# A change to a kernel

A Trainium2 kernel in raw Bass. Each change is traced through the code before it is run; then its result is given, and at the end why.

## The inputs

From the reference program:

~~~python
D_MODEL = 2048
BATCH = 1
SEQ = 128
DEPTH = 4
DEC_BATCH = 1
DEC_SEQ = 256
PAST_LEN = 128
GRID_W = 64
N_MIXERS = 3
N_A = (DEPTH + 2) // 3
N_B = (DEPTH + 1) // 3
N_C = DEPTH // 3
NORM_EPS = 1e-6
MLA_HEADS = 16
QK_NOPE = 128
QK_ROPE = 64
V_HEAD = 128
KV_LORA = 512
MLA_WIDTH = MLA_HEADS * V_HEAD
MLA_NQ = MLA_HEADS * (QK_NOPE + QK_ROPE)
MLA_IN = MLA_NQ + KV_LORA + QK_ROPE + MLA_WIDTH
ROPE_BASE = 10000.0
Q_BLOCK = 128
S5_WIDTH = D_MODEL
S5_GROUP = 16
S5_GROUPS = S5_WIDTH // S5_GROUP
S5_STATE = 64
DT_MIN = 1e-3
DT_MAX = 1e-1
GLA_HEADS = 4
GLA_DK = D_MODEL // 2 // GLA_HEADS
GLA_DV = D_MODEL // GLA_HEADS
GATE_RANK = 16
GATE_NORM = 16.0
GLA_CHUNK = 64
GLA_NK = GLA_HEADS * GLA_DK
GLA_NV = GLA_HEADS * GLA_DV
GLA_IN = 2 * GLA_NK + 2 * GLA_NV + 2 * GATE_RANK
kernel_name = "hybrid_diffusion_mla_s5_gla_step"
~~~

The reference program's inputs, by name, type and shape:

~~~text
x_prompt: float32 [1, 128, 2048]
x_sample: float32 [1, 256, 2048]
cache_mla_ckv: float32 [1, 2, 128, 512]
cache_mla_krope: float32 [1, 2, 128, 64]
state_s5: float32 [1, 1, 2, 128, 64, 2]
state_gla: float32 [1, 1, 2, 4, 256, 512]
c: float32 [1, 2048]
c_ctx: float32 [2048]
ada_w: float32 [4, 2048, 6144]
ada_b: float32 [4, 6144]
norm_pre: float32 [4, 2048]
norm_post: float32 [4, 2048]
mla_w_in: float32 [2, 2048, 5696]
mla_kv_norm: float32 [2, 512]
mla_w_ukv: float32 [2, 512, 4096]
mla_w_out: float32 [2, 2048, 2048]
s5_w_in: float32 [1, 2048, 4096]
s5_a_re: float32 [1, 2, 128, 64]
s5_a_im: float32 [1, 2, 128, 64]
s5_log_dt: float32 [1, 2, 128]
s5_b_re: float32 [1, 2, 128, 64, 16]
s5_b_im: float32 [1, 2, 128, 64, 16]
s5_c_re: float32 [1, 2, 128, 16, 64]
s5_c_im: float32 [1, 2, 128, 16, 64]
s5_d: float32 [1, 2048]
s5_w_glu: float32 [1, 2048, 2048]
s5_b_glu: float32 [1, 2048]
s5_w_out: float32 [1, 2048, 2048]
gla_w_in: float32 [1, 2048, 6176]
gla_w_g2: float32 [1, 2, 16, 1024]
gla_b_g: float32 [1, 2, 1024]
gla_norm: float32 [1, 512]
gla_w_out: float32 [1, 2048, 2048]
~~~

## The kernel

This version passes the check below. Parts that the changes do not touch are left out, as marked.

~~~python
from contextlib import ExitStack
import numpy as np
import concourse.bass as bass
from concourse import mybir
ALU = mybir.AluOpType
ACT = mybir.ActivationFunctionType
AX = mybir.AxisListType
F32 = mybir.dt.float32
U32 = mybir.dt.uint32
F32R = mybir.dt.float32r
P = 128
D = 2048
KT = D // P
CTX, LAT, PAST = 128, 256, 128
TOK = CTX + LAT
NT = TOK // P
# ... lines 17 to 20 left out
GC = 512
HEADS, NOPE, ROPE, VH, LORA = 16, 128, 64, 128, 512
NQ = HEADS * (NOPE + ROPE)
KEYS = CTX + LAT + PAST
SM_SCALE = float(NOPE + ROPE) ** -0.5
ROPE_BASE, GRID_W = 10000.0, 64
SG, SC, SN, ST = 128, 16, 64, 8
SCH = TOK // ST
SCX = CTX // ST
GH, GDK, GDV, GRANK, GCH = 4, 256, 512, 16, 64
# ... lines 31 to 38 left out
HB, SLICE = 16, 752
X_BACK = (8, 10, 12)
def shape_constants():
# ... lines 42 to 49 left out
    for r in range(P):
# ... lines 51 to 53 left out
        first = d % half < half // 2
# ... lines 55 to 63 left out
def layer_jobs(layers):
    jobs = []
    for l in layers:
        jobs += {
            0: [(f"q{l}", 8, 384), (f"ckv{l}", 1, GC), (f"krope{l}", 1, ROPE), (f"gate{l}", 4, GC), (f"ukv{l}", 2, GC),
                (f"out{l}", 4, GC)],
            1: [(f"{name}{l}", 4, GC) for name in ("u", "gate", "glu", "out")],
            2: [(f"glr{l}", 1, 2 * GRANK)] + [(f"{name}{l}", n, GC) for name, n in GLA_ORDER] + [(f"out{l}", 4, GC)],
        }[l % 3]
    return jobs
def banks_used(name):
    if name[:3] in ("ckv", "out") or name[0] == "v" or (name[0] == "q" and name[1:].isdigit()):
        return NT
    if name[:3] == "glr" or name[:5] == "krope":
        return 1
# ... lines 79 to 88 stand in the diff
def ada_after(layers):
    return {("q0", g): ADA_START + g for g in range(ADA_TENSOR - ADA_START)}
def summed_sets(layers):
    def chunks(name, first, end):
        per = chunks_of(name)
        return [(name, n // per, n % per) for n in range(first, end)]
# ... lines 95 to 137 left out
def build(nc, ins, outs, consts, layers=range(DEPTH)):
    ctx = ExitStack()
    with ctx:
# ... lines 141 to 145 left out
        with nc.sbuf_tensor("w_hi", [P, 2, 4, GC], F32R) as w_hi, nc.sbuf_tensor("w_lo", [P, 2, 4, GC], F32R) as w_lo:
# ... lines 147 to 156 left out
        with nc.sbuf_tensor("hT_lo", [P, KT, TOK], F32R) as hT_lo, nc.sbuf_tensor("hT_hi", [P, KT, TOK], F32R) as hT_hi:
            pass
        scratch = sb("scratch", [P, 2 * KT * TOK])
        h32 = scratch[:, 0:KT * TOK].rearrange("p (a b) -> p a b", a=KT)
# ... lines 161 to 164 left out
        SETS = summed_sets(layers)
# ... lines 166 to 170 left out
        def nth(l):
            return sum(1 for m in layers if m < l and m % 3 == l % 3)
        def view(at, *shape):
            n = int(np.prod(shape))
            assert at + n <= ARENA, (at, shape)
            v = arena[:, at:at + n]
            if len(shape) == 2:
                return v.rearrange("p (a b) -> p a b", a=shape[0])
            if len(shape) == 3:
                return v.rearrange("p (a b c) -> p a b c", a=shape[0], b=shape[1])
            if len(shape) == 5:
                return v.rearrange("p (a b c d e) -> p a b c d e", a=shape[0], b=shape[1], c=shape[2], d=shape[3])
            if len(shape) == 4:
                return v.rearrange("p (a b c d) -> p a b c d", a=shape[0], b=shape[1], c=shape[2])
            return v
        banks = [ctx.enter_context(nc.psum_tensor(f"bank{i}", [P, 512], F32)) for i in range(8)]
# ... lines 187 to 191 left out
        ada_turned = sem("ada_turned")
        silu_in = sem("silu_in")
        hi_ready = sem("hi_ready")
        lo_ready = sem("lo_ready")
        chunk_used = sem("chunk_used")
        h_ready = sem("h_ready")
        h_hi_ready = sem("h_hi_ready")
        sums_ready = sem("sums_ready")
        bank_taken = [sem(f"bank_taken{m}") for m in range(4)]
# ... lines 201 to 218 left out
        def chunk(name, g, s):
            return DENSE[name, g, s]
        def taken_before(name, g, m):
            return sum(m in banks_of(*k) for k in groups_[:groups_.index((name, g))])
# ... lines 223 to 225 left out
        def chunk_summed(eng, n):
            name, g, s = dense[n]
            if not banks_used(name):
                eng.wait_ge(kv_ready, 4 * sum(not banks_used(k[0]) for k in dense[:n + 1]))
            elif s == chunks_of(name) - 1:
                eng.wait_ge(sums_ready, SUMS[name, g] + banks_used(name))
            else:
                eng.wait_ge(chunk_used, sum(k[2] < chunks_of(k[0]) - 1 and banks_used(k[0]) > 0 for k in dense[:n + 1]))
        def raw_of(name, g, s):
            return raw[:, RING[name, g, s] % 4, :, :]
        def all_tiles(slot, cols):
            return slot.rearrange("p k n -> p (k n)")[:, 0:KT * cols].rearrange("p (k n) -> p k n", n=cols)
        def load_chunk(sp, name, g, s, src, cols):
            r = RING[name, g, s]
            if r >= 4:
# ... lines 241 to 245 left out
                else:
                    sp.wait_ge(lo_ready, chunk(before, n, q) + 1)
# ... lines 248 to 262 left out
        def load_job(sp, name, groups, weight, col0, cols=GC):
            load_parts(sp, name, weight, col0, cols, 0, 4 * groups)
        def load_parts(sp, name, weight, col0, cols, first, end):
            wv = weight.rearrange("(s k p) n -> s p k n", k=4, p=P)
# ... lines 267 to 302 stand in the diff
                        bank_wait(m)
                if ahead:
                    ahead(s)
                if (name, g) in ADA_AFTER:
                    pe_ada_part(pe, ADA_AFTER[name, g], s)
                if between:
                    between(s)
        def glr_sums(pe, l):
            name, width = f"glr{l}", 2 * GRANK
            pe.wait_ge(lo_ready, chunk(name, 0, 0) + 1)
            slot = chunk(name, 0, 0) % 2
            hi, lo = (all_tiles(w[:, slot, :, :], width) for w in (w_hi, w_lo))
            pe.wait_ge(bank_taken[3], taken_before(name, 0, 3))
            first_banks(l)(3)
            for q in range(4):
                pe.wait_ge(h_lo_ready, h_quarter(f"norm{l}", q))
# ... lines 319 to 325 left out
        def set_taken(f):
            return ADA_TENSOR + len(ADA_READ) + 2 * f + 1
# ... lines 328 to 339 left out
        def pe_ada_turn(pe, a):
            pe.wait_ge(ada_copied, a + 1)
            if a - 1 in ADA_READ:
                pe.wait_ge(ada_turned, a + ada_reads(a))
# ... lines 344 to 346 left out
            mm.then_inc(ada_turned, 1)
        def pe_ada_take(pe, f):
            groups, _, places = SETS[f]
            pe.wait_ge(ada_summed, sums_before(groups[-1]) + 33)
            pe.wait_ge(ada_turned, set_taken(f) - 1)
# ... lines 352 to 355 left out
            mm.then_inc(ada_turned, 1)
# ... lines 357 to 362 left out
        def dve_ada_step(a, k):
            s, f = k // 4, SET_OF[a]
            first = a == SETS[f][0][0]
            if k % 4 == 0:
                chunk_landed(nc.vector, "ada", a, s)
            if k == 0 and first:
                nc.vector.wait_ge(ada_turned, set_taken(f) - 1)
# ... lines 370 to 375 left out
            for o in (2 * (k % 4), 2 * (k % 4) + 1):
                kk, c = ((0, 0), (1, 0), (0, 1), (2, 0), (1, 1), (3, 0), (2, 1), (3, 1))[o]
# ... lines 378 to 380 left out
                got = raw_of("ada", a, s)[:, kk, :]
# ... lines 382 to 395 left out
        def pool_silu(pool, r):
            c0, c1, _, _ = SETS[[f for f in SILU_PLACED if SILU_PLACED[f] == r][0]][2]
            to = view(c0, 2, c1 - c0)[:, :, 0:GC]
            for q in range(4):
                nc.gpsimd.dma_start(to[32 * q:32 * q + 32, :, :],
                                    silu_dram[:, q * GC:(q + 1) * GC].unsqueeze(0).broadcast_to([32, 2, GC])).then_inc(silu_in, 16)
# ... lines 402 to 405 left out
        def x_free(eng, l):
            if parked(l) == 1:
                eng.wait_ge(norm_turned, KT)
# ... lines 409 to 416 left out
        def dve_ada(last, parts):
            nc.vector.wait_ge(ada_turned, last + 1 + ada_reads(last))
            for l, j0, j1 in parts:
                tt = dve_ada_add(l, j0, j1, j0)
            tt.then_inc(ada_turned, 1)
        def dve_ada_add(l, j0, j1, at):
            bias = vecs[:, 2 + l // 2, (l % 2) * 64 + j0:(l % 2) * 64 + j1]
            got = banks[5][:, 2 * at:2 * (at + j1 - j0)].rearrange("p (j c) -> p j c", c=2)
            return nc.vector.tensor_tensor(mod[:, l, j0:j1, :], got, bias.unsqueeze(2).broadcast_to([P, j1 - j0, 2]), ALU.add)
        jobs = layer_jobs(layers)
        def split_chunk(eng, name, g, s):
            cols = [j[2] for j in jobs if j[0] == name][0]
            n = chunk(name, g, s)
            raw_ = raw_of(name, g, s)
            if cols == 384:
                parts = [(slice(0, 256), 0, NOPE), (slice(256, 384), NOPE, NOPE + ROPE)]
                src = raw_[:, :, 0:cols].rearrange("p k (h n) -> p k h n", h=2)
                pick = lambda to, out, a, b: (to[:, n % 2, :, out].rearrange("p k (h n) -> p k h n", h=2), src[:, :, :, a:b])
            elif cols == ROPE:
                parts = [(slice(d * ROPE, (d + 1) * ROPE), 0, ROPE) for d in range(2)]
                pick = lambda to, out, a, b: (all_tiles(to[:, n % 2, :, :], P)[:, :, out], all_tiles(raw_, ROPE)[:, :, a:b])
            elif cols == 2 * GRANK:
                parts = [(slice(0, cols), 0, cols)]
                pick = lambda to, out, a, b: (all_tiles(to[:, n % 2, :, :], cols), all_tiles(raw_, cols))
            else:
                parts = [(slice(0, cols), 0, cols)]
                pick = lambda to, out, a, b: (to[:, n % 2, :, out], raw_[:, :, a:b])
            if eng == "act":
                chunk_landed(nc.scalar, name, g, s)
                if n >= 2:
                    chunk_summed(nc.scalar, n - 2)
                for part in parts:
                    dst, src_ = pick(w_hi, *part)
                    nc.scalar.activation(dst, src_, ACT.Copy)
                nc.scalar.drain().then_inc(hi_ready, 1)
            elif eng == "pool":
                nc.gpsimd.wait_ge(hi_ready, n + 1)
                nc.gpsimd.wait_ge(lo_ready, n)
                for part in parts:
                    dst, src_ = pick(w_lo, *part)
                    nc.gpsimd.tensor_tensor(dst, src_, pick(w_hi, *part)[0], ALU.subtract).then_inc(lo_ready, 1)
            else:
                nc.vector.wait_ge(hi_ready, n + 1)
                if by_pool(n - 1):
                    nc.vector.wait_ge(lo_ready, n)
                for part in parts:
                    dst, src_ = pick(w_lo, *part)
                    nc.vector.tensor_tensor(dst, src_, pick(w_hi, *part)[0], ALU.subtract)
                nc.vector.drain().then_inc(lo_ready, 1)
        def by_pool(n):
            name, g, s = dense[n] if n >= 0 else ("", 0, 0)
            first, end = {"gate0": (3, 10), "out0": (3, 16), "glu1": (2, 16), "out1": (3, 16), "out2": (4, 16)}.get(name, (99, 99))
            return first <= 4 * g + s < end
        def pool_splits(name, first, end):
            for n in range(first, end):
                split_chunk("pool", name, n // 4, n % 4)
        def split_next(eng, name, g):
            n = chunk(name, g, chunks_of(name) - 1) + 1 if name else 0
# ... lines 475 to 480 stand in the diff
                for s in range(1, chunks_of(name) + 1):
                    if ahead:
                        ahead(g, s)
                    steps = SUM_STEPS.get((name, g, s - 1), []) if eng == "dve" else []
# ... lines 485 to 491 stand in the diff
                            split_chunk(eng, name, g, s)
                    else:
                        split_next(eng, name, g)
                    if s == 1 and eng == "act" and (name, g - 1) in ADA_AFTER:
                        act_ada(ADA_AFTER[name, g - 1])
                    for a, k in steps[early:]:
                        dve_ada_step(a, k)
                    if between:
                        between(g, s)
                if write:
                    write(g)
            if eng == "act" and (name, groups - 1) in ADA_AFTER:
                act_ada(ADA_AFTER[name, groups - 1])
        def bank_ready(eng, name, g, m):
            eng.wait_ge(sums_ready, SUMS[name, g] + m + 1)
        def bank_free(eng, m):
            eng.drain().then_inc(bank_taken[m], 1)
        h_splits = {"act": 0, "dve": 0}
        h_lo_ready = sem("h_lo_ready")
        H_SETS = [f"{kind}{l}" for l in layers for kind in (("norm", "y", "mix") if l % 3 == 1 else ("norm", "mix"))]
        def h_quarter(name, q):
            return 4 * H_SETS.index(name) + q + 1
        def split_h(eng, quarters=range(4), h32=h32):
            for q in quarters:
                k = slice(4 * q, 4 * q + 4)
                h_splits[eng] += 1
                if eng == "act":
                    nc.scalar.activation(hT_hi[:, k, :], h32[:, k, :], ACT.Copy)
                    nc.scalar.drain().then_inc(h_hi_ready, 1)
                else:
                    nc.vector.wait_ge(h_hi_ready, h_splits[eng])
                    nc.vector.tensor_tensor(hT_lo[:, k, :], h32[:, k, :], hT_hi[:, k, :], ALU.subtract).then_inc(h_lo_ready, 1)
        def act_copy(out, in_):
            return nc.scalar.activation(out, in_, ACT.Copy)
# ... lines 526 to 530 left out
        def vec(name, at=0, n=16):
            tile_, col = VEC[name]
            return vecs[:, tile_, col + at:col + at + n]
        from_layer = {l: {} for l in range(DEPTH)}
        qn = view(0, HEADS, TOK)
        qr = view(6144, HEADS // 2, TOK)
# ... lines 537 to 544 stand in the diff
        sin_t = view(tmp0 + 5376, LAT)
        swap_t = view(tmp0 + 5632, P)
        krT = view(tmp0 + 5760, KEYS)
        rope_tmp = view(tmp0 + 6272, 2, LAT)
# ... lines 549 to 555 stand in the diff
        G_small = view(12544, 2, KT)
        gate_rows = view(14656, P)[0:2 * KT, :]
        gates_dram = nc.dram_tensor("gates_dram", (DEPTH, 2, D), F32, kind="Internal").ap()
        p_sb = view(tmp0 + 4096, 2, 3, LAT + PAST)
        pT = view(tmp0 + 6400, 4, LAT)
# ... lines 561 to 583 left out
        ckv_hi_ready = sem("ckv_hi_ready")
        ckv_lo_ready = sem("ckv_lo_ready")
# ... lines 586 to 594 left out
        exps_ready = sem("exps_ready")
# ... lines 596 to 624 left out
        def turned_latents(k):
            return banks[k % 8][:, CTX:TOK]
        def pe_norm(pe, l):
            def turn(k, t):
                return nc.tensor.matmul(turned_tile(k, t), x[:, t, k * P:(k + 1) * P], root_diag[:, t, :],
                                        start=True, stop=True, skip_group_check=True)
            for t in range(NT):
                pe.wait_ge(diag_ready, NT * (parked(l) - 1) + t + 1)
# ... lines 633 to 639 stand in the diff
                        turn(m + 8, t)
                else:
                    for k in range(8):
# ... lines 643 to 645 left out
            for k in range(8, KT):
# ... lines 647 to 653 left out
        def gates_turned_at(l):
            return banks[3 if l % 3 == 2 else 6][0:2 * KT, 0:P]
        def pe_turn_gates(pe, l):
            if l % 3 == 2:
                pe.wait_ge(bank_taken[3], taken_before(f"out{l}", 1, 3))
            pe.wait_ge(gates_ready, 2 * parked(l) - 1)
            nc.tensor.transpose(gates_turned_at(l), G_small.rearrange("p c k -> p (c k)"), ident[:, :]).then_inc(gates_turned, 1)
        def pe_out(pe, l):
# ... lines 662 to 678 stand in the diff
                    if (g, s) == (4, 0):
                        pe_ada_turn(pe, 11)
                    if (g, s) == (8, 0):
# ... lines 682 to 684 left out
            def between(g):
                return (lambda s: pe_s5_between(pe, 4 * g + s)) if l == 0 else None
            for g in range(8):
                group_sums(pe, f"q{l}", g, [P] * 3, bank_wait=first_banks(l) if g == 0 else None, between=between(g), ahead=ahead(g),
                           inputs=f"norm{l}" if g == 0 else None)
# ... lines 690 to 700 left out
        def pe_keys(pe, l, n):
            base = nth(l)
            if 4 <= n < 8:
                kt = n - 4
                pe.wait_ge(kv_normed, base + 1)
                if kt >= 2:
                    pe.wait_ge(kv_turned_copied, 4 * base + kt - 1)
# ... lines 708 to 710 left out
            elif n == 8:
                pe.wait_ge(kv_turned_copied, 4 * base + 3)
                nc.tensor.transpose(banks[6][:, TOK:KEYS], kr_sb[:, 3, :], ident[:, :])
                nc.tensor.transpose(banks[6][:, 0:ROPE], krT[0:ROPE, 0:CTX], ident[0:ROPE, 0:ROPE]).then_inc(kr_turned, 1)
            elif 9 <= n < 14:
                i = n - 9
                if i == 0:
                    pe.wait_ge(kv_turned_copied, 4 * base + 4)
                elif i == 1:
                    pe.wait_ge(kr_taken, base + 1)
                else:
                    pe.wait_ge(rotated_taken, 5 * base + i - 1)
# ... lines 723 to 726 left out
        def act_keys(act, l, n):
            if n == 0:
                for t in range(NT):
                    nc.scalar.activation(qn_junk, ckv_sb[:, t, :], ACT.Square, accum_out=ss[:, t:t + 1])
                    nc.scalar.drain()
                nc.scalar.activation(rs, ss, ACT.Sqrt, scale=1.0 / LORA, bias=eps_c).then_inc(kv_root_ready, 1)
            if 5 <= n < 9:
                act.wait_ge(kv_turned, 4 * nth(l) + n - 4)
                act_copy(ckvT[:, n - 5, :], banks[6 + (n - 5) % 2][:, :]).then_inc(kv_turned_copied, 1)
        def dve_keys(dve, l, n):
            v = nc.vector
            if n == 1:
                dve.wait_ge(kv_root_ready, nth(l) + 1)
                v.reciprocal(rs, rs)
                dve.wait_ge(small_in, 16 * MLA_LOADS * (nth(l) + 1))
                v.drain()
                for t in range(NT):
                    stt = v.scalar_tensor_tensor(out=ckv_sb[:, t, :], in0=ckv_sb[:, t, :], scalar=rs[:, t:t + 1],
                                                 in1=gamma, op0=ALU.mult, op1=ALU.mult)
                stt.then_inc(kv_normed, 1)
            elif n == 9:
                dve.wait_ge(kr_turned, nth(l) + 1)
                v.tensor_copy(krT[:, TOK:KEYS], banks[6][:, TOK:KEYS])
                v.tensor_copy(kr_sb[:, 0, 0:ROPE], banks[6][:, 0:ROPE]).then_inc(kr_taken, 1)
            elif 10 <= n < 15:
                i = n - 10
                dve.wait_ge(rotated, 5 * nth(l) + i + 1)
                pair = range(2 * i, min(9, 2 * i + 2))
                dst = {j: qr[:, j, CTX:TOK] if j < 8 else krT[:, CTX:TOK] for j in pair}
                for j in pair:
                    tt = v.tensor_tensor(rope_tmp[:, j % 2, :], banks[7 - i % 2][:, (j % 2) * LAT:(j % 2 + 1) * LAT], sin_t, ALU.mult)
                tt.then_inc(rotated_taken, 1)
                for j in pair:
                    v.tensor_tensor(dst[j], dst[j], cos_t, ALU.mult)
                v.drain()
                for j in pair:
                    v.tensor_tensor(dst[j], dst[j], rope_tmp[:, j % 2, :], ALU.add)
                v.drain()
# ... lines 765 to 767 left out
        kv_copied = sem("kv_copied")
# ... lines 769 to 773 left out
        heads_done = sem("heads_done")
        def split_pair(eng, l, pair):
            if pair < 8:
                split_chunk(eng, f"ukv{l}", pair // 4, pair % 4)
            else:
# ... lines 779 to 794 stand in the diff
            def piece(pair, j):
# ... lines 796 to 822 stand in the diff
                    a, b = seen(t)
                    at = slice(t * P, (t + 1) * P)
                    for hh in range(2):
                        nc.tensor.matmul(score_bank(hh, t), qn[:, 2 * pair + hh, at], kT[:, pair % 2, hh, a:b],
                                         start=True, stop=False, skip_group_check=True)
                    for hh in range(2):
                        rows = slice(hh * ROPE, (hh + 1) * ROPE)
                        mm = nc.tensor.matmul(score_bank(hh, t), qr[rows, pair, at], kr_both[rows, a:b],
                                              start=False, stop=True, skip_group_check=True)
                mm.then_inc(scores_ready, 1)
            def turn_probs(h):
                pe.wait_ge(probs_ready, base + h + 1)
                p = p_sb[:, h % 2]
                for kk in range(3):
                    for t in (1, 2):
                        at = (kk % 2) * LAT + (t - 1) * P
                        nc.tensor.transpose(banks[4 + kk // 2][:, at:at + P], p[:, t, kk * P:(kk + 1) * P], ident[:, :])
                nc.tensor.transpose(banks[5][:, LAT:LAT + P], p[:, 0, 0:P], ident[:, :]).then_inc(probsT_ready, 1)
            def weighted_sum(h):
                n, pair, hh = base + h, h // 2, h % 2
                pe.wait_ge(probsT_copied, 2 * (n + 1))
# ... lines 844 to 855 stand in the diff
            for pair in range(8):
                more = pair + 1 < 8
                if more:
# ... lines 859 to 874 stand in the diff
            act.wait_ge(zeroed, 1)
            nc.scalar.activation(small[96:128, 62:63], rows_v[96:128, 1, 0:1], ACT.Silu)
            act.wait_ge(rows_turned, 1)
# ... lines 878 to 896 left out
        def act_norm(act, l):
# ... lines 898 to 900 left out
            for q in range(4):
                for k in (4 * q, 4 * q + 2):
                    act.wait_ge(norm_turned, KT * n + k + 1)
# ... lines 904 to 916 left out
        def act_out(act, l):
# ... lines 918 to 939 left out
            def between(g, s):
                if (g, s) == (0, 1) and l % 3 == 2:
                    act.wait_ge(g_gated, 16)
                    split_h("act", [3], g_res)
            stream("act", f"out{l}", write, between)
        def act_mla(act, st, l):
# ... lines 946 to 957 left out
            def ahead(g, s):
# ... lines 959 to 973 left out
            stream("act", f"ckv{l}", ckv_write, lambda g, s: prepare(8, s), lambda g, s: ahead(8, s))
            stream("act", f"krope{l}")
            def gate_write(g):
                if (l, g) == (0, 3):
                    act.wait_ge(ada_summed, sums_before(19) + 33)
                if (l, g) == (3, 0):
                    act.wait_ge(ada_turned, set_taken(7))
                for m in range(4):
# ... lines 982 to 990 stand in the diff
                act.wait_ge(maxes_ready, base + h + 1)
                for t in range(3):
                    a, b = seen(t)
                    nc.scalar.activation(p_sb[:, h % 2, t, 0:b - a], score_bank(h, t), ACT.Exp, scale=SM_SCALE,
                                         bias=mx[h % 2][:, t:t + 1], accum_out=sm[h % 2][:, t:t + 1])
                nc.scalar.drain().then_inc(exps_ready, 1)
            def probsT_copy(h):
                act.wait_ge(probsT_ready, base + h + 1)
                act_copy(pT[:, 1:3, :], banks[4][:, :].rearrange("p (a b) -> p a b", a=2))
# ... lines 1000 to 1003 left out
            for pair in range(8):
                exps(2 * pair)
# ... lines 1006 to 1022 stand in the diff
            st = Stages(nc.vector)
            nc.vector.memset(eps_c, EPS)
            nc.vector.memset(silu_pad[:, 2 * KT:], 0.0).then_inc(silu_ready, 1)
# ... lines 1026 to 1055 left out
        def dve_norm(dve, l):
# ... lines 1057 to 1059 left out
            def take(k):
                dve.wait_ge(norm_turned, KT * n + k + 1)
# ... lines 1062 to 1083 left out
        def dve_out(dve, l):
            v, n = nc.vector, parked(l) - 1
            def between(g, s):
                if (g, s) == (0, 1) and l in (1, 2):
                    dve_ada_take((3, 5)[l - 1])
                if (g, s) == (0, 1):
                    if l % 3 == 2:
                        dve_gate_o(3, 1)
                    dve.wait_ge(gates_turned, n + 1)
                    v.drain()
                    v.tensor_copy(gate_rows, gates_turned_at(l)).then_inc(gates_ready, 1)
                    if l % 3 == 2:
                        split_h("dve", [3], g_res)
                if (g, s) == (3, 3) and l != layers[-1]:
                    dve_ada_take((1, 4, 6)[l])
                    v.drain()
                    dve_scales(l + 1)
            def write(g):
                if g == 0:
                    dve.wait_ge(gates_moved, 16 * 2 * (n + 1))
                for t in range(NT):
                    dve.wait_ge(out_squared, 4 * NT * n + NT * g + t + 1)
                    bank = banks_of(f"out{l}", g)[t]
                    tt = v.tensor_tensor(o_sb[:, t, g * GC:(g + 1) * GC], banks[bank][:, :],
                                         gate_bc[:, TILE_COND[t], g * GC:(g + 1) * GC], ALU.mult)
                    if bank < 4:
                        tt.then_inc(bank_taken[bank], 1)
                    if g == 3:
# ... lines 1112 to 1115 left out
                        for cols in halves if l == layers[-1] else (slice(0, D),):
                            v.scalar_tensor_tensor(out=x[:, t, cols], in0=o_sb[:, t, cols], scalar=rs[:, t:t + 1],
                                                   in1=x[:, t, cols], op0=ALU.mult, op1=ALU.add).then_inc(x_added, 1)
# ... lines 1119 to 1127 left out
        def dve_mla(dve, st, l):
# ... lines 1129 to 1137 left out
            stream("dve", f"q{l}", None if l == 0 else q_write, prepare)
            stream("dve", f"ckv{l}", None, lambda g, s: prepare(8, s))
            if l == 0:
                dve_ada(15, ((1, 0, 16),))
            x_free(dve, l)
            def krope_write(g):
                bank_ready(nc.vector, f"krope{l}", g, 0)
# ... lines 1145 to 1154 stand in the diff
            dve.wait_ge(stored, 32 * (nth(l) + 1))
            base = 16 * nth(l)
            def maxes(h):
                dve.wait_ge(scores_ready, 8 * nth(l) + h // 2 + 1)
# ... lines 1159 to 1163 left out
            def normalize(h):
                dve.wait_ge(exps_ready, base + h + 1)
# ... lines 1166 to 1172 left out
            def gate_head(h):
                dve.wait_ge(heads_ready, base + h + 1)
                nc.vector.tensor_tensor(h32[:, h, :], banks[6][:, 0:TOK], gateT[:, h, :], ALU.mult)
                nc.vector.drain().then_inc(heads_done, 1)
            def probsT_copy(h):
                dve.wait_ge(probsT_ready, base + h + 1)
# ... lines 1179 to 1184 left out
            for pair in range(8):
# ... lines 1186 to 1191 left out
                    gate_head(2 * pair - 1)
                normalize(2 * pair + 1)
                probsT_copy(2 * pair)
# ... lines 1195 to 1206 stand in the diff
        g_gate = view(6144, GH, 2, 2, TOK)
        g_res = view(6144, KT, TOK)
        g_mask = view(12288, 2, GCH)
# ... lines 1210 to 1257 left out
        def pe_gla(pe, st, l):
# ... lines 1259 to 1281 left out
            def turning(h):
                def between(s):
                    if s < 2:
                        pe_turn_o(pe, h, 2 * s)
                        pe_turn_o(pe, h, 2 * s + 1)
# ... lines 1287 to 1318 left out
        def pe_unit(pe, l, h):
            hh, group = h % 2, f"r{h}_{l}"
            for d in range(2):
# ... lines 1322 to 1329 left out
                qt, kt, kda, kd = g_qt[d], g_kt[d], g_kda[d], g_kd[d]
# ... lines 1331 to 1377 left out
        def act_gla(act, st, l):
# ... lines 1379 to 1421 left out
            def head_decays(h, group):
                def between(g, s):
                    if g == group and s == 2:
                        decays(h, 0)
                    if g == group and s == 3:
                        decays(h, 1)
# ... lines 1428 to 1459 left out
        def act_unit(act, h):
            act.wait_ge(g_att_ready, h + 1)
            for d in range(2):
                first, second = slice(d * GCH, (d + 1) * GCH), slice((1 - d) * GCH, (2 - d) * GCH)
# ... lines 1464 to 1477 left out
        def dve_gla(dve, st, l):
# ... lines 1479 to 1527 left out
            def exponents(h, d):
                b, _, tiles = halves(h, d)
# ... lines 1530 to 1537 left out
            def decayed(h, d):
                _, k, tiles = halves(h, d)
# ... lines 1540 to 1558 left out
                last, before = ((5, 4), (2, 3))[d]
# ... lines 1560 to 1570 left out
            def gate(h, half):
# ... lines 1572 to 1627 left out
        def dve_unit(dve, h):
            v = nc.vector
            dve.wait_ge(g_att_ready, h + 1)
            for d in range(2):
                for b in range(2):
                    rows = slice(b * GCH, (b + 1) * GCH)
                    own = g_att[rows, :, rows]
                    got = banks[6][rows, NT * d * GCH:NT * (d + 1) * GCH].rearrange("p (t c) -> p t c", t=NT)
# ... lines 1636 to 1775 left out
        FILL_C, FILL_POW, FILL_B = 0, 8, 12
# ... lines 1777 to 1780 left out
        def pe_s5_fills(pe, a):
            for f in FILL_AFTER[a]:
# ... lines 1783 to 1790 left out
                bank = fill_bank(f)
                if f < FILL_POW:
                    r, d, k = f // 4, f // 2 % 2, f % 2
                    for t in range(8):
                        for g2 in range(2):
                            cols = ident[:, :].rearrange("p (a h q) -> p a h q", h=2, q=SC)[:, :, g2, :]
# ... lines 1797 to 1984 left out
        def dve_s5_in_weights(dve, hb):
# ... lines 1986 to 1998 left out
            for d in range(2):
# ... lines 2000 to 2002 left out
                last = v.tensor_tensor(im, im, t[:, 0], ALU.add)
            last.then_inc(s5_w_ready, 1)
        def dve_s5_out_weights(dve, hb):
# ... lines 2006 to 2014 left out
            for d in range(2):
# ... lines 2016 to 2018 left out
                last = v.scalar_tensor_tensor(out=im, in0=im, scalar=-1.0, in1=t[:, 0], op0=ALU.mult, op1=ALU.subtract)
# ... lines 2020 to 2256 left out
        def pe_s5(pe, st, l):
            for g in range(4):
                group_sums(pe, f"u{l}", g, [P] * 4, bank_wait=first_banks(l) if g == 0 else None,
                           inputs=f"norm{l}" if g == 0 else None)
# ... lines 2261 to 2359 left out
        def act_s5(act, st, l):
# ... lines 2361 to 2368 left out
            def gate_write(g):
# ... lines 2370 to 2468 left out
        def dve_s5(dve, st, l):
# ... lines 2470 to 2511 left out
            def gated(q):
                dve.wait_ge(glu_ready, 4 * nth(l) + q + 1)
# ... lines 2514 to 2564 left out
        def pool_mla(pool, l):
            j = l // 3
            pool.wait_ge(h_lo_ready, h_quarter(f"norm{l}", 3))
# ... lines 2568 to 2578 left out
            pool.wait_ge(kv_normed, nth(l) + 1)
            nc.gpsimd.dma_start(outs[2][0, j], ckv_sb[:, 0, :]).then_inc(stored, 16)
            if l == 0:
                pool_splits("gate0", 7, 10)
# ... lines 2583 to 2588 stand in the diff
                    load_ada(sp, a, s)
            for l in layers:
                j = l // 3
# ... lines 2592 to 2624 left out
            for t in range(NT):
                to = outs[0][0] if t == 0 else outs[1][0, (t - 1) * P:t * P, :]
                for n, cols in enumerate(halves):
                    sp.wait_ge(x_added, NT * (len(layers) - 1) + 2 * t + n + 1)
                    nc.sync.dma_start(to[:, cols], x[:, t, cols]).then_inc(result_out, 16)
# ... lines 2630 to 2640 left out
def kernel(**inputs):
# ... lines 2642 to 2653 left out
    got = run_bass_kernel_spmd(nc, [data], core_ids=[0]).results[0]
    return tuple(got[f"out_{i}"] for i in range(len(_OUTS)))
~~~

## The check

Each version is built for the chip and then run in the instruction-level simulator with its race detector on. The run must end, and the outputs must be finite and agree with the reference within bounds. A version can fail by a data race, a semaphore race, a deadlock, NaN or inf, wrong values, a read of memory that it has not written, or a refusal by the build. The simulator fills memory that was never written with NaN and refuses most reads of bytes that still belong to an earlier tile.

## Change 1, to the kernel above

~~~diff
--- before.py
+++ after.py
@@ -79,10 +79,11 @@
     if name[:3] == "ukv":
         return 0
     return 4
-OUT_ASIDE = (3, 6, 7)
+OUT_BANKS = ((0, 1, 2), (3, 6, 7), (0, 1, 2), (0, 1, 2))
+OUT_BANKS_MLA = ((7, 0, 1), (3, 6, 2), (7, 0, 1), (2, 0, 1))
 def banks_of(name, g):
     if name[:3] == "out":
-        return OUT_ASIDE if g == 1 else range(NT)
+        return (OUT_BANKS if int(name[3:]) % 3 else OUT_BANKS_MLA)[g]
     return range(3, 4) if banks_used(name) == 1 else range(banks_used(name))
 def chunks_of(name):
     return 1 if name[:5] == "krope" or name[:3] == "glr" else 4
@@ -267,36 +268,41 @@
             for n in range(first, end):
                 g, s = n // 4, n % 4
                 load_part(sp, name, g, s, wv[s, :, :, col0 + g * cols:col0 + (g + 1) * cols], cols)
-        def group_sums(pe, name, g, tiles, cols=GC, bank_wait=None, between=None, ahead=None, inputs=None):
+        def tile_sums(pe, name, g, s, n_tile, tiles, cols=GC, bank_wait=None):
             tiles_in = KT // chunks_of(name)
+            slot, m = chunk(name, g, s) % 2, banks_of(name, g)[n_tile]
+            hi, lo = (w[:, slot, :, :] if tiles_in == 4 else all_tiles(w[:, slot, :, :], P) for w in (w_hi, w_lo))
+            if s == 0 and m < 4 and taken_before(name, g, m):
+                pe.wait_ge(bank_taken[m], taken_before(name, g, m))
+            if s == 0 and bank_wait:
+                bank_wait(m)
+            for k in range(tiles_in):
+                kt = 4 * s + k
+                first, last = kt == 0, kt == KT - 1
+                if tiles is not None:
+                    width = tiles[n_tile]
+                    at = sum(tiles[:n_tile])
+                    for n, (wp, hp) in enumerate(((hi, hT_hi), (hi, hT_lo), (lo, hT_hi))):
+                        mm = nc.tensor.matmul(banks[m][0:width, 0:TOK], wp[:, k, at:at + width],
+                                              hp[:, kt, :], start=(first and n == 0), stop=(last and n == 2))
+                else:
+                    for n, (hp, wp) in enumerate(((hT_hi, hi), (hT_hi, lo), (hT_lo, hi))):
+                        mm = nc.tensor.matmul(banks[m][:, 0:cols], hp[:, kt, n_tile * P:(n_tile + 1) * P],
+                                              wp[:, k, 0:cols],
+                                              start=(first and n == 0), stop=(last and n == 2))
+            return mm
+        def group_sums(pe, name, g, tiles, cols=GC, bank_wait=None, between=None, ahead=None, inputs=None, summed=0, tile_done=None):
             for s in range(chunks_of(name)):
                 pe.wait_ge(lo_ready, chunk(name, g, s) + 1)
                 if inputs:
                     pe.wait_ge(h_lo_ready, h_quarter(inputs, s))
-                slot = chunk(name, g, s) % 2
-                hi, lo = (w[:, slot, :, :] if tiles_in == 4 else all_tiles(w[:, slot, :, :], P) for w in (w_hi, w_lo))
-                for n_tile, m in enumerate(banks_of(name, g)):
-                    if s == 0 and m < 4 and taken_before(name, g, m):
-                        pe.wait_ge(bank_taken[m], taken_before(name, g, m))
-                    if s == 0 and bank_wait:
-                        bank_wait(m)
-                    for k in range(tiles_in):
-                        kt = 4 * s + k
-                        first, last = kt == 0, kt == KT - 1
-                        if tiles is not None:
-                            width = tiles[n_tile]
-                            at = sum(tiles[:n_tile])
-                            for n, (wp, hp) in enumerate(((hi, hT_hi), (hi, hT_lo), (lo, hT_hi))):
-                                mm = nc.tensor.matmul(banks[m][0:width, 0:TOK], wp[:, k, at:at + width],
-                                                      hp[:, kt, :], start=(first and n == 0), stop=(last and n == 2))
-                        else:
-                            for n, (hp, wp) in enumerate(((hT_hi, hi), (hT_hi, lo), (hT_lo, hi))):
-                                mm = nc.tensor.matmul(banks[m][:, 0:cols], hp[:, kt, n_tile * P:(n_tile + 1) * P],
-                                                      wp[:, k, 0:cols],
-                                                      start=(first and n == 0), stop=(last and n == 2))
+                for n_tile in range(len(banks_of(name, g))) if s >= summed else ():
+                    mm = tile_sums(pe, name, g, s, n_tile, tiles, cols, bank_wait)
                     if s == chunks_of(name) - 1:
                         mm.then_inc(sums_ready, 1)
-                if s < chunks_of(name) - 1:
+                    if tile_done:
+                        tile_done(s, n_tile)
+                if summed <= s < chunks_of(name) - 1:
                     mm.then_inc(chunk_used, 1)
                 if s == 0 and inputs and bank_wait:
                     for m in range(4, 8):
@@ -475,6 +481,7 @@
             if n < len(dense) and not (eng == "dve" and by_pool(n)):
                 split_chunk(eng, *dense[n])
         SPLIT_IN_NORM = [f"{('q', 'u', 'glr')[l % 3]}{l}" for l in layers if l != layers[0]]
+        SPLIT_IN_ATTENTION = [f"out{l}" for l in layers if l % 3 == 0]
         def stream(eng, name, write=None, between=None, ahead=None):
             groups = [j[1] for j in jobs if j[0] == name][0]
             for g in range(groups):
@@ -485,7 +492,7 @@
                     early = 1 if steps and steps[0][1] % 4 else 0
                     for a, k in steps[:early]:
                         dve_ada_step(a, k)
-                    if (g, s) == (0, 1) and name in SPLIT_IN_NORM:
+                    if (g, s) == (0, 1) and (name in SPLIT_IN_NORM or name in SPLIT_IN_ATTENTION):
                         pass
                     elif s < chunks_of(name):
                         if not (eng == "dve" and by_pool(chunk(name, g, s))):
@@ -537,8 +544,8 @@
         gateT = view(9216, HEADS, TOK)
         tmp0 = 15360
         ckv_sb = view(tmp0, 4, LORA)
-        ckv_hi = hT_hi[:, :, :].rearrange("p a b -> p (a b)")[:, 0:4 * KEYS].rearrange("p (a b) -> p a b", a=4)
-        ckv_lo = hT_hi[:, :, :].rearrange("p a b -> p (a b)")[:, 4 * KEYS:8 * KEYS].rearrange("p (a b) -> p a b", a=4)
+        ckv_hi, ckv_lo = (hT_hi[:, :, :].rearrange("p a b -> p (a b)")[:, at:at + 4 * KEYS].rearrange("p (a b) -> p a b", a=4)
+                          for at in (4 * TOK, 4 * TOK + 4 * KEYS))
         kr_sb = view(tmp0 + 4096, 4, P)
         gamma = view(tmp0 + 4608, LORA)
         cos_t = view(tmp0 + 5120, LAT)
@@ -549,7 +556,9 @@
         kT = view(tmp0, 2, 2, KEYS)
         kr_both = view(tmp0 + 2048, KEYS)
         ckvT = view(tmp0 + 2048, 4, KEYS)
-        v_sb = scratch[:, 10240:12288].rearrange("p (b t v) -> p b t v", b=2, t=4)
+        V_AT = ((tmp0 + 2560, tmp0 + 3072), (tmp0 + 3584, 0))
+        def v_part(pair, t):
+            return view(V_AT[pair % 2][t // 2], 2, 2 * VH)
         o_sb = view(0, NT, D)
         gate_bc = view(6144, 2, D)
         sq_junk = view(10240, D)
@@ -633,7 +642,7 @@
                 if t == 0:
                     for k in (3, 4, 5, 6, 7, 11, 12, 13, 14, 15):
                         turn(k, t)
-                    for m in range(NT):
+                    for m in banks_of("out1" if l == layers[0] else f"out{l - 1}", 3):
                         if l != layers[0]:
                             pe.wait_ge(bank_taken[m], taken_before(f"out{l - 1}", 3, m) + 1)
                         turn(m, t)
@@ -662,17 +671,25 @@
             def gate_bank(m):
                 if m == (3 if l % 3 == 2 else 6):
                     pe.wait_ge(gates_ready, 2 * parked(l))
+            def bank_wait(g):
+                def second(m):
+                    pe.wait_ge(bank_taken[0], taken_before(f"out{l}", 2, 0))
+                return gate_bank if g == 1 else (lambda m: second(m) if m == 7 else None) if g == 2 and l % 3 == 0 else None
+            def tile_done(s, n_tile):
+                if (s, n_tile) == (1, 0):
+                    pe_turn_gates(pe, l)
             for g in range(4):
                 def between(s, g=g):
                     if (g, s) == (0, 0) and l % 3 == 2:
                         pe_turn_o(pe, 3, 2)
                         pe_turn_o(pe, 3, 3)
-                    if (g, s) == (0, 0):
+                    if (g, s) == (0, 0) and l % 3:
                         pe_turn_gates(pe, l)
                     if (g, s) == (3, 2) and l != layers[-1]:
                         pe_ada_take(pe, (1, 4, 6)[l])
+                early = g == 0 and l % 3 == 0
                 group_sums(pe, f"out{l}", g, None, between=between, inputs=f"mix{l}" if g == 0 else None,
-                           bank_wait=gate_bank if g == 1 else None)
+                           bank_wait=bank_wait(g), summed=int(early), tile_done=tile_done if early else None)
         def pe_mla(pe, st, l):
             def ahead(g):
                 def step(s):
@@ -779,16 +796,19 @@
                 split_next(eng, f"ukv{l}", 1)
         def score_bank(h, t):
             return banks[2 * (h % 2) + (t == 2)][:, 384:512] if t == 0 else banks[2 * (h % 2) + (t == 2)][:, 0:384]
+        def piece_bank(pair, j):
+            return banks[7] if pair else banks[(7, 6, 4, 5)[j]]
         def copy_piece(eng, l, pair, j):
             unit, copy = {"act": (nc.scalar, act_copy), "dve": (nc.vector, nc.vector.tensor_copy)}[eng]
             if j % 2 != (eng == "act"):
                 return
             unit.wait_ge(kv_ready, 32 * nth(l) + 4 * pair + j + 1)
+            got = piece_bank(pair, j)[:, :]
             if j < 2:
-                copy(kT[:, pair % 2, j, :], banks[7][:, :])
+                copy(kT[:, pair % 2, j, :], got)
             else:
                 t = 2 * (j - 2)
-                copy(v_sb[:, pair % 2, t:t + 2, :], banks[7][:, :].rearrange("p (a b) -> p a b", a=2))
+                copy(v_part(pair, t), got.rearrange("p (a b) -> p a b", a=2))
             unit.drain().then_inc(kv_copied, 1)
         def pe_attention(pe, st, l):
             base = 16 * nth(l)
@@ -796,27 +816,30 @@
                 n = 2 * base + 4 * pair + j
                 if j == 0:
                     pe.wait_ge(lo_ready, chunk(f"ukv{l}", pair // 4, pair % 4) + 1)
-                if n:
+                if n and (pair or j == 0):
                     pe.wait_ge(kv_copied, n)
+                if (pair, j) == (0, 3):
+                    pe.wait_ge(ada_turned, set_taken((0, 7)[nth(l)]) + 1)
+                bank = piece_bank(pair, j)
                 slot = chunk(f"ukv{l}", pair // 4, pair % 4) % 2
                 if j < 2:
                     for kt in range(4):
                         if pair == 0 and j == 0:
                             pe.wait_ge(ckv_lo_ready, 4 * nth(l) + kt + 1)
                         for m, (wp, cp) in enumerate(((w_hi, ckv_hi), (w_hi, ckv_lo), (w_lo, ckv_hi))):
-                            mm = nc.tensor.matmul(banks[7][:, 0:KEYS], wp[:, slot, kt, j * 256:j * 256 + P],
+                            mm = nc.tensor.matmul(bank[:, 0:KEYS], wp[:, slot, kt, j * 256:j * 256 + P],
                                                   cp[:, kt, :], start=(kt == 0 and m == 0), stop=(kt == 3 and m == 2))
                 else:
                     for t in (2 * (j - 2), 2 * (j - 2) + 1):
                         for kt in range(4):
                             for m, (cp, wp) in enumerate(((ckv_hi, w_hi), (ckv_hi, w_lo), (ckv_lo, w_hi))):
-                                mm = nc.tensor.matmul(banks[7][:, (t % 2) * 256:(t % 2 + 1) * 256],
+                                mm = nc.tensor.matmul(bank[:, (t % 2) * 256:(t % 2 + 1) * 256],
                                                       cp[:, kt, t * P:(t + 1) * P],
                                                       wp[:, slot, kt, :].rearrange("p (h x) -> p h x", h=2)[:, :, NOPE:],
                                                       start=(kt == 0 and m == 0), stop=(kt == 3 and m == 2))
                 mm.then_inc(kv_ready, 1)
             def scores(pair):
-                pe.wait_ge(kv_copied, 2 * base + 4 * pair + 2)
+                pe.wait_ge(kv_copied, 2 * base + 4 * pair + (2 if pair else 3))
                 if pair:
                     pe.wait_ge(exps_ready, base + 2 * pair)
                 for t in range(3):
@@ -844,12 +867,22 @@
                 pe.wait_ge(kv_copied, 2 * base + 4 * pair + 4)
                 if h:
                     pe.wait_ge(heads_done, n)
-                v_ = v_sb[:, pair % 2, :, hh * VH:(hh + 1) * VH]
-                nc.tensor.matmul(banks[6][:, 0:CTX], v_[:, 0, :], pT[:, 0, 0:CTX], start=True, stop=True)
+                v_ = [v_part(pair, t)[:, t % 2, hh * VH:(hh + 1) * VH] for t in range(4)]
+                nc.tensor.matmul(banks[6][:, 0:CTX], v_[0], pT[:, 0, 0:CTX], start=True, stop=True)
                 for kk in range(3):
-                    mm = nc.tensor.matmul(banks[6][:, CTX:TOK], v_[:, 1 + kk, :], pT[:, 1 + kk, :],
+                    mm = nc.tensor.matmul(banks[6][:, CTX:TOK], v_[1 + kk], pT[:, 1 + kk, :],
                                           start=(kk == 0), stop=(kk == 2))
                 mm.then_inc(heads_ready, 1)
+            def first_output(n_tile):
+                if n_tile == 0:
+                    pe.wait_ge(lo_ready, chunk(f"out{l}", 0, 0) + 1)
+                    pe.wait_ge(h_lo_ready, h_quarter(f"mix{l}", 0))
+                    pe.wait_ge(kv_copied, 2 * base + 32)
+                else:
+                    pe.wait_ge(exps_ready, base + HEADS - 1)
+                mm = tile_sums(pe, f"out{l}", 0, 0, n_tile, None)
+                if n_tile == NT - 1:
+                    mm.then_inc(chunk_used, 1)
             for j in range(4):
                 piece(0, j)
             scores(0)
@@ -859,16 +892,15 @@
                     piece(pair + 1, 0)
                 if pair:
                     weighted_sum(2 * pair - 1)
-                if more:
-                    piece(pair + 1, 1)
+                piece(pair + 1, 1) if more else first_output(0)
                 turn_probs(2 * pair)
-                if more:
-                    piece(pair + 1, 2)
+                piece(pair + 1, 2) if more else first_output(1)
                 weighted_sum(2 * pair)
                 turn_probs(2 * pair + 1)
                 if more:
                     piece(pair + 1, 3)
                     scores(pair + 1)
+            first_output(2)
             weighted_sum(HEADS - 1)
         def act_program(act):
             st = Stages(nc.scalar)
@@ -982,9 +1014,13 @@
                     bank_ready(nc.scalar, f"gate{l}", g, m)
                     nc.scalar.activation(gateT[:, 4 * g + m, :], banks[m][:, 0:TOK], ACT.Silu)
                     bank_free(nc.scalar, m)
-            stream("act", f"gate{l}", gate_write, lambda g, s: act_keys(act, l, 4 * g + s - 1))
-            for kt in range(4):
-                act_copy(ckv_hi[:, kt, :], ckvT[:, kt, :]).then_inc(ckv_hi_ready, 1)
+            def between(g, s):
+                act_keys(act, l, 4 * g + s - 1)
+                if (g, s) == (3, 4):
+                    chunk_summed(nc.scalar, chunk(f"gate{l}", 3, 2))
+                    for kt in range(4):
+                        act_copy(ckv_hi[:, kt, :], ckvT[:, kt, :]).then_inc(ckv_hi_ready, 1)
+            stream("act", f"gate{l}", gate_write, between)
             act.wait_ge(stored, 32 * (nth(l) + 1))
             base = 16 * nth(l)
             def exps(h):
@@ -1006,17 +1042,20 @@
                 exps(2 * pair + 1)
                 if pair + 1 < 8:
                     copy_piece("act", l, pair + 1, 1)
+                else:
+                    split_chunk("act", f"out{l}", 0, 1)
                 probsT_copy(2 * pair)
                 if pair + 1 < 8:
                     split_pair("act", l, pair + 2)
                 else:
-                    act.wait_ge(heads_done, base + 4)
-                    split_h("act", [0])
+                    act.wait_ge(heads_done, base + 8)
+                    split_h("act", [1])
                 probsT_copy(2 * pair + 1)
                 if pair + 1 < 8:
                     copy_piece("act", l, pair + 1, 3)
-            act.wait_ge(heads_done, base + 8)
-            split_h("act", [1])
+                if pair == 4:
+                    act.wait_ge(heads_done, base + 4)
+                    split_h("act", [0])
             act.wait_ge(heads_done, base + HEADS)
             split_h("act", [2, 3])
         def dve_program(dve):
@@ -1145,10 +1184,16 @@
                 nc.vector.tensor_copy(krT[:, 0:TOK], banks[3][:, 0:TOK])
                 bank_free(nc.vector, 3)
             stream("dve", f"krope{l}", krope_write)
-            stream("dve", f"gate{l}", None, lambda g, s: dve_keys(dve, l, 4 * g + s - 1))
-            for kt in range(4):
-                dve.wait_ge(ckv_hi_ready, 4 * nth(l) + kt + 1)
-                nc.vector.tensor_tensor(ckv_lo[:, kt, :], ckvT[:, kt, :], ckv_hi[:, kt, :], ALU.subtract).then_inc(ckv_lo_ready, 1)
+            def between(g, s):
+                dve_keys(dve, l, 4 * g + s - 1)
+                if (g, s) == (3, 4):
+                    for kt in range(4):
+                        dve.wait_ge(ckv_hi_ready, 4 * nth(l) + kt + 1)
+                        if kt == 2:
+                            bank_ready(dve, f"gate{l}", 3, 3)
+                        nc.vector.tensor_tensor(ckv_lo[:, kt, :], ckvT[:, kt, :], ckv_hi[:, kt, :], ALU.subtract)\
+                            .then_inc(ckv_lo_ready, 1)
+            stream("dve", f"gate{l}", None, between)
             nc.vector.drain()
             nc.vector.tensor_copy(kr_both, krT)
             dve_ada_take((0, 7)[nth(l)])
@@ -1195,12 +1240,15 @@
                 if pair + 1 < 8:
                     copy_piece("dve", l, pair + 1, 2)
                     split_pair("dve", l, pair + 2)
+                else:
+                    split_chunk("dve", f"out{l}", 0, 1)
                 gate_head(2 * pair)
                 probsT_copy(2 * pair + 1)
-            split_h("dve", [0])
             gate_head(HEADS - 1)
             dve_gates(l)
-            split_h("dve", [1, 2, 3])
+            h_splits["dve"] += 2
+            dve.wait_ge(h_lo_ready, h_quarter(f"mix{l}", 1))
+            split_h("dve", [2, 3])
         g_qk = view(0, 2, 2, 2, TOK)
         g_o = [view(1536 * hh, NT, GDV) for hh in range(2)]
         g_v = view(3072, 2, NT, GDV)
@@ -2583,6 +2631,10 @@
             pool.wait_ge(kr_taken, nth(l) + 1)
             nc.gpsimd.dma_start(outs[3][0, j], kr_sb[:, 0, 0:ROPE]).then_inc(stored, 16)
             pool.wait_ge(stored, 32 * (nth(l) + 1))
+            for q in range(2):
+                k = slice(4 * q, 4 * q + 4)
+                pool.wait_ge(h_hi_ready, h_quarter(f"mix{l}", q))
+                nc.gpsimd.tensor_tensor(hT_lo[:, k, :], h32[:, k, :], hT_hi[:, k, :], ALU.subtract).then_inc(h_lo_ready, 1)
         def sp_program(sp):
             for a in range(ADA_START):
                 for s in range(4):
~~~

### Trace

1. Hunks in order:
- `OUT_BANKS`/`OUT_BANKS_MLA`: PSUM banks of the out sums. MLA uses (7,0,1),(3,6,2),(7,0,1),(2,0,1).
- `tile_sums`, `group_sums(summed, tile_done)`: loop body moved out; `chunk_used` only for `s >= summed`.
- `SPLIT_IN_ATTENTION`: stream skips the split of out chunk 1.
- `ckv_hi`, `ckv_lo`: moved to hT_hi columns 1536 and 3584.
- `v_part`: V moved into the arena.
- `pe_norm`: bank order. `pe_out`: a bank 7 wait, and the gate transpose later.
- `piece_bank`, `copy_piece`, `piece`, `scores`: banks 7, 6, 4, 5 for pair 0, and the `kv_copied` waits.
- `first_output`: out group 0, step 0 inside attention.
- `act_mla`, `dve_mla`: ckv splits move into the gate stream; earlier `split_h` and out split.
- `pool_mla`: hT_lo quarters 0 and 1.

2. ckv placement. hT_hi is 16*384 = 6144 columns, in quarters of 1536. ckv_hi is 1536..3584 and ckv_lo 3584..5632, so quarter 0 stays free. At (3,4) ACT runs `chunk_summed(nc.scalar, chunk(f"gate{l}", 3, 2))`, so step 2 is summed and quarters 0..2 are read. Step 3 reads only 4608 up. DVE's kt 0 and 1 end at 4608; kt 2 starts there, behind `bank_ready(dve, f"gate{l}", 3, 3)`. No overlap remains.

3. Can (3,4) deadlock? ACT needs PE's step 2. DVE needs ACT's copies, then PE's step 3, whose weights were split before. ACT's write of group 3 comes after its copies. `act_keys` and `dve_keys` get n = 15, beyond their last branches. The printed lines show no cycle.

4. V placement. tmp0 = 15360. kT ends at tmp0+2048 and kr_both at +2560; V takes +2560..+4096, where p_sb begins. This covers ckvT rows 1..3, but a V copy waits for `kv_ready`, whose matmuls waited for all four `ckv_lo_ready`. Odd pairs put t = 2,3 at arena 0..512, over qn heads 0 and 1. `piece(1, 3)` stands after `scores(0)` on PE, and matmuls complete in program order per the Trainium skill's TensorE page, so the copy follows the qn reads. Pair 7's V there is read before o_sb can be written, since out needs every head. Places of the ada sets are left out.

5. First output. Tile 0 uses bank 7 behind `kv_copied >= 2*base + 32`, every piece. Tile 1 uses bank 0, head 14's scores, behind `exps_ready >= base + 15`. Tile 2 uses bank 1, also head 14's. Its `chunk_used` replaces the one that `summed=1` drops, so counts agree. Head 15 uses banks 2 and 3, which first_output avoids.

6. The mix halves. ACT: `split_h("act",[0])` at pair 4 writes 0..1536, outside ckv. [1] at pair 7 overwrites ckv_hi, but ACT already waited for pair 7's piece 3 in `copy_piece("act", l, 7, 3)`. [2,3] follow all heads. Pool waits `h_hi_ready` for 4i+1 and 4i+2 and increments `h_lo_ready`; DVE adds 2 to `h_splits` and waits `h_quarter(mix,1)` before its own increments. So the two incrementing engines are ordered and each value names one quarter. GpSimd touches SBUF only.

7. Out chunk 1 is split by ACT and DVE at pair 7; the skip in `stream` removes the second split for both. ACT waits for the last ukv chunk's sums, already issued. This fits.

8. Out banks. Group 2 reuses bank 7: `second` waits `bank_taken[0]` through group 0, whose increment on tile 1 follows tile 0's read on DVE. Group 1 uses bank 6 behind `gates_ready >= 2*parked`. The transpose into bank 6 waits `gates_ready`, after `gate_head(15)`. pe_norm's set {0,1,2} is unchanged.

9. Pair 0's pieces. Before, `if n: pe.wait_ge(kv_copied, n)` put each piece behind the preceding copy, so the increments were strictly ordered. Now `if n and (pair or j == 0)` drops this for j = 1, 2, 3. The banks are distinct (7, 6, 4, 5), so PE issues all four freely. Bank 5 waits for `ada_turned`. Banks 6 and 7 are free, because the DVE rotations precede ckv_lo. Bank 4's earlier user is not fully printed.

10. Who increments `kv_copied`? `if j % 2 != (eng == "act"): return` sends j = 0, 2 to DVE and 1, 3 to ACT. For layer 0, DVE waits `kv_ready` 1 and 3; ACT waits 2 and 4. Neither waits for the other, so DVE's pair and ACT's pair interleave freely.

11. `scores(0)` waits `kv_copied >= 3`. Which increments meet it? Either {0, 2, 1} or {0, 1, 3}: if DVE lags on copy 2, ACT's fourth piece supplies the third count; otherwise DVE's third piece does. Does scores have its data? Three counts with at most two per engine always contain copies 0 and 1, which are kT[0] and kT[1]. Numerically the read is safe, yet the wait is met by different increments on different schedules, which the check names as a semaphore race. `pe.wait_ge(ada_turned, ...)` before piece 3 narrows timing, but orders DVE's take, not copy 2, before ACT's copy 3.

12. Could another line order copies 2 and 3? `unit.wait_ge(kv_ready, ...)` only follows PE; PE's piece 3 waits nothing from copy 2. The initial calls on ACT and DVE are in left-out lines, but `copy_piece` itself is printed and holds no cross-engine wait. The later waits, `+4` in `weighted_sum` and n = 4 for piece(1,0), are totals. From pair 1 on, every piece waits for the preceding count.

13. `turn_probs(0)` overwrites banks 4 and 5 after `probs_ready`, which follows exps and normalize on the same two engines, so the copied pieces have left those banks.

14. Weighing: data placement, banks and mix splits close. The one exposed place is the intermediate wait of 3 on `kv_copied`, fed by two unordered engines. Values would stay right, so only a strict semaphore check stops it; whether it counts an intermediate threshold with a safe common subset is not shown. The forecast is a semaphore race at `scores(0)` of layer 0, with passing the main alternative.

Verdict before the run: it fails with a semaphore race (chance of passing: 40 in 100).

### Result

The version failed with a semaphore race.

~~~text
SemaphoreRace: Activation (I-18133) increments semaphore 153:kv_copied from 3 to 4 and is not ordered after PE (I-3709)'s wait for it >= 3, which can be met by DVE (I-21627) (incremented it to 1), DVE (I-21630) (incremented it to 3) and also by DVE (I-21627) (incremented it to 1) and this update: on hardware the wait may pass after either.
~~~

## Trying a fix

Step 11 found it: PE's wait for 3 on kv_copied in scores(0) can be met by DVE's two copies plus either DVE's increment to 3 or ACT's. A threshold of 4 counts every pair 0 copy and leaves the pieces unchained.

~~~diff
--- before.py
+++ after.py
@@ -840,5 +840,5 @@
                 mm.then_inc(kv_ready, 1)
             def scores(pair):
-                pe.wait_ge(kv_copied, 2 * base + 4 * pair + (2 if pair else 3))
+                pe.wait_ge(kv_copied, 2 * base + 4 * pair + (2 if pair else 4))
                 if pair:
                     pe.wait_ge(exps_ready, base + 2 * pair)
~~~

All four pieces precede scores(0) on PE, so reaching 4 needs every copy and has one possible set of increments; pair 1's copies follow that set, because piece(1, 0) comes later on PE. The message shows ACT's fourth copy does not follow this wait, so a deadlock is unlikely. What remains is a fault that stopped the check from going further, such as an unprinted earlier user of bank 4 or an ada place under the moved V. Chance of passing: 80 in 100.

The patched version passed the check.

The run confirms that a threshold of 4 is met by one set of increments and does not deadlock; it was not run on a chip. "DVE's two copies plus either DVE's increment to 3 or ACT's" is false: the increment to 3 is DVE's second copy, so the sets are copies 0, 1, 2 or 0, 1, 3. The threshold of 4 over-orders: `scores(0)` reads no V, and its overlap with the last V copy goes. Making piece 3 wait for 3 would be another place, since only copies 0, 1 and 2 can meet that wait; it was not run.

## Why change 1 failed

The rule for a wait for at least a count decides: an increment that a wait did not count is safe when ordered after the wait or after the counted increments. Copy 3 follows neither. Before the change, `if n: pe.wait_ge(kv_copied, n)` ordered the copies.

The code indicates that a chip reads correct data here: each engine drains before its increment, and any three counts include both `kT` halves. Only the checker objects; a chip is not run.

The trace in hindsight. The trace's forecast was right. Steps 9 to 11 decided it, and they hold: the dropped guard, the engine split and the two sets that reach 3.

Step 12 rested partly on the left-out initial calls of `copy_piece`; the message confirms that nothing there orders ACT's increment to 4 after the wait, or after DVE's increment to 3. Step 11's remark on what `ada_turned` orders rested on the left-out body of `dve_ada_take`. Step 9 left bank 4's earlier user open, and step 4 the ada places; the patched version keeps those lines, and the check raised nothing on them.

Step 14's doubt, whether a threshold with a safe common subset counts, is settled: it does. No second fault showed.

To carry over. When a change removes waits that serialised two engines' increments of one semaphore, recheck each wait on it: an increment that the wait does not count, but that can help meet it in place of a counted one, must be ordered after the wait or after the increments that it counts. Otherwise two sets of increments can meet the wait and the checker reports a race, even where every set of increments that can meet the wait contains the needed data.
